# A change to a kernel

A Trainium2 kernel in Tile. Each change is traced through the code before it is run; then its result is given, and at the end why.

## The inputs

From the reference program:

~~~python
D_MODEL = 1024
BATCH = 1
SEQ = 1024
DEPTH = 1
HEAD_DIM = 64
N_Q_HEADS = 8
N_KV_HEADS = 2
Q_PER_KV = N_Q_HEADS // N_KV_HEADS
ATTN_WIDTH = N_Q_HEADS * HEAD_DIM
KV_WIDTH = N_KV_HEADS * HEAD_DIM
ROPE_PAIRS = HEAD_DIM // 4
ROPE_THETA = 10000.0
Q_BLOCK = 128
POOL_WINDOWS = (2, 4, 8, 16)
N_POOL_GROUPS = len(POOL_WINDOWS)
POOL_WIDTH = D_MODEL - ATTN_WIDTH
POOL_GROUP_DIM = POOL_WIDTH // N_POOL_GROUPS
MIX_WIDTH = ATTN_WIDTH + POOL_WIDTH
IN_WIDTH = ATTN_WIDTH + 2 * KV_WIDTH + POOL_WIDTH
D_FF = ((8 * D_MODEL // 3 + 255) // 256) * 256
GRID_W = 64
EPS = 1e-6
kernel_name = "hybrid_gqa_axialrope_multiscale_pool_swiglu"
_drawn_inputs = setup_inputs
def setup_inputs(seed: int = 0) -> dict:
    key = jax.random.key(seed)
    ks = jax.random.split(key, 14)
    f32 = jnp.float32
    def nrm(k, shape, fan_in):
        return jax.random.normal(k, shape, f32) * fan_in ** -0.5
    def gain(k, shape):
        return 1.0 + 0.05 * jax.random.normal(k, shape, f32)
    res_scale = (2 * DEPTH) ** -0.5
    return {
        "x": jax.random.normal(ks[0], (BATCH, SEQ, D_MODEL), f32),
        "norm1_g": gain(ks[1], (DEPTH, D_MODEL)),
        "w_in": nrm(ks[2], (DEPTH, D_MODEL, IN_WIDTH), D_MODEL),
        "q_norm_g": gain(ks[3], (DEPTH, HEAD_DIM)),
        "k_norm_g": gain(ks[4], (DEPTH, HEAD_DIM)),
        "pool_w": nrm(ks[5], (DEPTH, N_POOL_GROUPS, POOL_GROUP_DIM, POOL_GROUP_DIM), POOL_GROUP_DIM),
        "pool_b": 0.02 * jax.random.normal(ks[6], (DEPTH, N_POOL_GROUPS, POOL_GROUP_DIM), f32),
        "pool_scale": gain(ks[7], (DEPTH, POOL_WIDTH)),
        "w_out": nrm(ks[8], (DEPTH, MIX_WIDTH, D_MODEL), MIX_WIDTH) * res_scale,
        "norm2_g": gain(ks[9], (DEPTH, D_MODEL)),
        "w_gate": nrm(ks[10], (DEPTH, D_MODEL, D_FF), D_MODEL),
        "w_up": nrm(ks[11], (DEPTH, D_MODEL, D_FF), D_MODEL),
        "w_down": nrm(ks[12], (DEPTH, D_FF, D_MODEL), D_FF) * res_scale,
    }
def setup_inputs(seed=0):
    import zlib
    import numpy as np
    out = dict(_drawn_inputs(seed))
    spreads = {}
    factors = {'q_norm_g': 8.0, 'k_norm_g': 8.0, 'pool_b': 5.816, 'pool_scale': 2.678, 'norm2_g': 3.146}
    for name, (base, spread) in spreads.items():
        noise = np.random.default_rng([zlib.crc32(name.encode()), seed]).standard_normal(out[name].shape)
        drawn = base * np.exp(spread * noise) if base else spread * noise
        out[name] = __import__('jax').numpy.asarray(drawn.astype(out[name].dtype))
    for name, factor in factors.items():
        out[name] = (out[name] * factor).astype(out[name].dtype)
    return out
~~~

## The kernel

This version passes the check below. Parts that the changes do not touch are left out, as marked.

~~~python
from contextlib import ExitStack
import numpy as np
import concourse.bass as bass
import concourse.tile as tile
from concourse import mybir
from concourse.masks import make_identity
from concourse._compat import with_exitstack
F32 = mybir.dt.float32
F32R = mybir.dt.float32r
BF16 = mybir.dt.bfloat16
I32 = mybir.dt.int32
AF = mybir.ActivationFunctionType
ALU = mybir.AluOpType
AX = mybir.AxisListType.X
P = 128
S = 1024
D = 1024
NT = S // P
NK = D // P
HD = 64
NQ = 8
NKV = 2
AW = NQ * HD
KW = NKV * HD
PW = 512
NG = 4
WINDOWS = (2, 4, 8, 16)
FF = 2816
NF = FF // P
HALF = S // 2
GRID_W = 64
THETA = 10000.0
EPS = 1e-6
PAD = 8
EDGE = NG * 2 * PAD
NCONST = EDGE + 2 * NK + 2 * NG
PARTS = NK // 2
AHEAD = 2
NSLOT = 33
NRAW = 3
K = {
# ... lines 42 to 47 left out
KORDER = (4, 5, 6, 7, 0, 1, 2, 3)
def rope_tables():
    pairs = HD // 4
    pos = np.arange(S)
    row = (pos // GRID_W).astype(np.float32)
    col = (pos % GRID_W).astype(np.float32)
    inv = np.float32(THETA) ** (-np.arange(pairs, dtype=np.float32) / np.float32(pairs))
    ar = row[:, None] * inv[None, :]
    ac = col[:, None] * inv[None, :]
    cr, sr, cc, sc = np.cos(ar), np.sin(ar), np.cos(ac), np.sin(ac)
    cos = np.concatenate([cr, cr, cc, cc], axis=1)
    sin = np.concatenate([-sr, sr, -sc, sc], axis=1)
    return np.stack([cos, sin]).astype(np.float32)
def edge_counts():
    e = np.ones((NG, 2, PAD), np.float32)
    for g, w in enumerate(WINDOWS):
        h = w // 2
        for t in range(h):
            e[g, 0, t] = 1.0 / (t + h)
        for i in range(h - 1):
            e[g, 1, i] = 1.0 / (w - 1 - i)
    return e.reshape(-1)
def columns(v):
    return np.asarray(v).reshape(-1, P).T
def halves_swapped(v):
    return np.asarray(v).reshape(2, 2, HD // 4)[:, ::-1].reshape(-1)
def head_gains(inputs):
    rows = []
    for name in ("q_norm_g", "k_norm_g"):
        g = inputs[name][0]
        rows += [np.asarray(g), halves_swapped(g)]
    return np.ascontiguousarray(np.broadcast_to(np.concatenate(rows), (P, 4 * HD)))
def pack_constants(inputs):
    rows = np.broadcast_to(edge_counts(), (P, EDGE))
    cols = [columns(inputs[n][0]) for n in ("norm1_g", "norm2_g", "pool_b", "pool_scale")]
    return np.ascontiguousarray(np.concatenate([rows] + cols, axis=1))
class Nothing:
    def __getattr__(self, name):
        return self
    def __call__(self, *args, **kwargs):
        return self
    def __getitem__(self, key):
        return self
    def __enter__(self):
        return self
    def __exit__(self, *args):
        return False
class Job:
    def __init__(self, gen, ready, rank):
        self.gen, self.ready, self.rank, self.spec, self.done = gen, ready, rank, None, False
        self.need, self.cost, self.waits = float("inf"), 0.0, []
    def advance(self):
        self.spec = next(self.gen, None)
        self.done = self.spec is None
        if isinstance(self.spec, list):
            self.waits += [(job, self.cost) for job in self.spec]
        elif not self.done:
            self.cost += self.spec[1]
class Flow:
    LATENCY = 0.15
    DMA_LATENCY = 2.2
    DMA_RATE = 280e3
    def __init__(self, ranks, engines="ADG"):
        self.ranks, self.all, self.work = ranks, [], 0.0
        self.now = 0.0
        self.free = dict.fromkeys(engines, 0.0)
        self.jobs = []
        self.wire = 0.0
        self.held = {}
    def start(self, job):
        while isinstance(job.spec, list):
            if not all(d.done for d in job.spec):
                return float("inf")
            job.ready = max([job.ready] + [d.ready for d in job.spec])
            job.advance()
        return float("inf") if job.done else max(self.free[job.spec[0]], job.ready)
    def issue(self, limit):
        best, first = None, (float("inf"),)
# ... lines 126 to 131 left out
        at = first[-1]
# ... lines 133 to 139 left out
    def pump(self):
        while self.issue(self.now):
            pass
    def add(self, gen, after=None):
        rank = self.ranks[len(self.all)] if self.ranks else 0.0
        job = Job(gen, self.now + self.LATENCY if after is None else after, rank)
        self.all.append(job)
        job.advance()
        self.jobs.append(job)
        return job
    def finish(self, jobs):
        for job in jobs:
            while not job.done:
                if not self.issue(float("inf")) and not job.done:
                    raise RuntimeError("a job waits for one that is never issued")
            self.now = max(self.now, job.ready)
    def tensor(self, cost, *jobs):
        self.pump()
        self.finish(jobs)
        for job in jobs:
            job.need = min(job.need, self.work)
        self.now += cost
        self.work += cost
    def claim(self, name, count):
        held = self.held.setdefault(name, [])
        if len(held) >= count:
            jobs = [j for j in held if j is not None]
            job = min(jobs, key=lambda j: (not j.done, j.ready))
            self.finish([job])
            for j in (job, jobs[0]):
                j.need = min(j.need, self.work)
            held.remove(job)
        held.append(None)
    def roomier(self, a, b, count):
        def free(name):
            held = self.held.setdefault(name, [])
            if len(held) < count:
                return False, 0.0
            return min(((not j.done, j.ready) for j in held if j is not None), default=(True, float("inf")))
        return min(a, b, key=free)
    def hold(self, name, job):
        held = self.held[name]
        held[held.index(None)] = job
    def needs(self):
        for job in reversed(self.all):
            for other, before in job.waits:
                other.need = min(other.need, job.need - (job.cost - before))
        return [job.need - job.cost for job in self.all]
    def load(self, size, after=0.0):
        self.wire = max(self.wire, after) + size / self.DMA_RATE
        return self.wire + self.DMA_LATENCY
    def quicker(self, *ways):
        return min(ways, key=lambda w: self.free[w[0]] + w[1])
def act(n, extra=0.0):
    return "A", 0.1 + 0.00084 * n + extra
def dve(n):
    return "D", 0.07 + 0.00104 * n
def dve_fast(n):
    return "D", 0.07 + 0.00056 * n
def pool(n):
    return "G", 0.1 + 0.00215 * n
def pool_scale(n):
    return "G", 0.1 + 0.00098 * n
# ... lines 203 to 207 left out
):
    nc = tc.nc
    def sb(stack, name, bufs=1, side=None):
        return stack.enter_context(tc.tile_pool(name=name, bufs=bufs, side=side, reuse_waits="tile"))
# ... lines 212 to 214 left out
    ps1 = ctx.enter_context(tc.tile_pool(name="ps1", bufs=4, space=bass.MemoryType.PSUM))
    pairs = ExitStack()
    ps2 = pairs.enter_context(tc.tile_pool(name="ps2", bufs=2, space=bass.MemoryType.PSUM))
    const = sb(ctx, "const")
    small = sb(ctx, "small", bufs=2)
    ident = const.tile([P, P], F32, name="ident")
    if not isinstance(nc, Nothing):
        make_identity(nc, ident)
    warm = const.tile([P, 1], F32, name="warm")
    nc.vector.memset(warm, 0.0)
    nc.scalar.activation(warm, warm, AF.Exp)
    pk = const.tile([P, NCONST], F32, name="pk")
# ... lines 227 to 230 left out
    PASSES = ((0, 0), (0, 1), (1, 0))
    flow = Flow(ranks)
    def bank(dt=F32):
        flow.claim("b1", 4)
        return ps1.tile([P, 512], dt, tag="b1", name="b1")
    def bank2(dt=F32):
        flow.claim("b2", 2)
        return ps2.tile([P, 1024], dt, tag="b2", name="b2")
    def split(hi, lo, src, n, both=False):
        way = flow.quicker(act(n), dve_fast(n), pool_scale(n)) if both else act(n)
        yield way
        if way[0] == "A":
            nc.scalar.activation(hi, src, AF.Copy)
        elif way[0] == "D":
            nc.vector.tensor_copy(hi, src)
        else:
            nc.gpsimd.tensor_scalar(hi, src, 1.0, 1.0, op0=ALU.mult, op1=ALU.mult)
        if both:
            yield from combine(n, lo, src, hi.bitcast(F32), ALU.subtract)
        else:
            yield dve(n)
            nc.vector.tensor_tensor(lo, src, hi.bitcast(F32), op=ALU.subtract)
    def combine(n, dst, a, b, op):
        way = flow.quicker(dve(n), pool(n))
        yield way
        (nc.gpsimd if way[0] == "G" else nc.vector).tensor_tensor(dst, a, b, op=op)
    def rstd(ssq, count, n, r):
        ms = small.tile([P, n], F32, tag=f"ms{n}", name="ms")
        i = small.tile([P, n], I32, tag=f"ri{n}", name="ri")
        a = small.tile([P, n], F32, tag=f"ra{n}", name="ra")
# ... lines 261 to 274 left out
    qp = qp_pool.tile([P, NT, D], F32, name="qp")
    wk = sb(ctx, "wk", bufs=NSLOT)
    rawp = sb(ctx, "raw", bufs=NRAW)
    keys, values = ExitStack(), ExitStack()
    held = sb(values, "vv", side="right")
    vv = held.tile([P, NT, NKV, 2, HD], F32R, name="vv")
    identr = held.tile([P, P], F32R, name="identr")
    nc.vector.tensor_copy(identr, ident)
    fold = held.tile([P, 2, P], F32R, name="fold")
# ... lines 284 to 286 left out
    kT = sb(keys, "kT").tile([P, NKV, 2, S], F32R, name="kT")
    def work(dt=F32, n=D):
        return wk.tile([P, n], dt, tag="wk", name="wk")
    readers = []
    def fetch(view, src, n=D):
        raw = rawp.tile([P, n], F32, tag="raw", name="raw")
        nc.sync.dma_start(view(raw), src)
        old = readers[-NRAW] if len(readers) >= NRAW else None
        readers.append(None)
        after = 0.0 if old is None else old.ready
        return raw, flow.load(P * n * 4, after), len(readers) - 1
    def consume(token, job):
        readers[token] = job
        return job
    hs = [[[work(F32R) for _ in range(NK // 2)] for _ in range(2)] for _ in range(2)]
    def hT(a, k, c0, n):
        h, c = divmod(c0, HALF)
        o = (k % 2) * HALF + c
        return hs[a][h][k // 2][:, o:o + n]
# ... lines 306 to 321 left out
    def load_x(ts, pieces=1):
        n = D // pieces
        for t in ts:
            for i in range(pieces):
                nc.sync.dma_start(qp[:, t, i * n:(i + 1) * n], x2d[t * P:(t + 1) * P, i * n:(i + 1) * n])
                at = flow.load(P * n * 4)
                for k in range(i * n // P, (i + 1) * n // P):
                    x_at[t, k] = at
    rx = const.tile([P, NT], F32, name="rx")
    ssq1 = const.tile([P, NT], F32, name="ssq1")
    rx_job, x_turned = {}, {}
    def stats_x(ts):
        def squares():
            for t in ts:
                yield act(D, 0.1)
                nc.scalar.activation(work(), qp[:, t, :], AF.Square, accum_out=ssq1[:, t:t + 1])
            c = slice(ts[0], ts[-1] + 1)
            yield from rstd(ssq1[:, c], D, len(ts), rx[:, c])
        job = flow.add(squares(), max(x_at[t, NK - 1] for t in ts))
        for t in ts:
            rx_job[t] = job
# ... lines 343 to 345 left out
        def evacuate(hi, lo, pt, k):
            yield act(n, 0.05)
            nc.scalar.activation(hi, pt[:, :n], AF.Copy, scale=g1[:, k:k + 1])
            yield dve(n)
            nc.vector.scalar_tensor_tensor(lo, pt[:, :n], g1[:, k:k + 1], hi.bitcast(F32), op0=ALU.mult, op1=ALU.subtract)
# ... lines 351 to 372 left out
        def evacuate():
            r = rx[:, t:t + 1]
            yield [rx_job[t]]
            yield act(KW, 0.1)
            nc.scalar.activation(qp[:, t, AW:AW + KW], pk[:, 0:KW], AF.Copy, scale=r)
            pv = pk[:, KW:2 * KW].rearrange("p (h d) -> p h d", d=HD)
            hi, lo = vv[:, t, :, 0, :], vv[:, t, :, 1, :]
            yield act(KW, 0.1)
            nc.scalar.activation(hi, pv, AF.Copy, scale=r)
            yield dve(KW)
            nc.vector.scalar_tensor_tensor(lo, pv, r, hi.bitcast(F32), op0=ALU.mult, op1=ALU.subtract)
# ... lines 384 to 386 left out
    tabs = {}
    def tables(raw, gb):
        src = raw.rearrange("p (j t d) -> p j t d", j=2, d=HD)
        for i, sc in ((1, 1.0), (0, HD ** -0.5)):
            r = work().rearrange("p (j t d) -> p j t d", j=2, d=HD)
            for j in range(2):
                yield dve(512)
                nc.vector.scalar_tensor_tensor(
                    r[:, j], src[:, j], sc, gb[:, i, j, :].unsqueeze(1).to_broadcast([P, NT, HD]),
                    op0=ALU.mult, op1=ALU.mult)
            tabs[i] = r
    def load_tables():
        gb = work(n=4 * HD).rearrange("p (i j d) -> p i j d", i=2, d=HD)
        nc.sync.dma_start(gb.rearrange("p i j d -> p (i j d)"), gains)
        raw, at, tok = fetch(lambda v: v.rearrange("p (j t d) -> p j t d", j=2, d=HD), rope.rearrange("j (t p) d -> p j t d", p=P))
        return consume(tok, flow.add(tables(raw, gb), at))
    def swap_mult(dst, src, table, heads):
        q5 = src.rearrange("p (h r s e) -> p h r s e", r=2, s=2, e=E4)
        t5 = dst.rearrange("p (h r s e) -> p h r s e", r=2, s=2, e=E4)
        B = table.rearrange("p (r s e) -> p r s e", r=2, s=2)
        for s in range(2):
            yield from combine(
                heads * HD // 2, t5[:, :, :, s, :], q5[:, :, :, 1 - s, :],
                B[:, :, s, :].unsqueeze(1).to_broadcast([P, heads, 2, E4]), ALU.mult)
    def k_finish(t0, n):
        yield [kv_job[t] for t in range(t0, t0 + n)]
        ts = slice(t0, t0 + n)
        part = lambda i: qp[:, ts, AW + i * KW:AW + (i + 1) * KW]
        raw, sq, qn, t1 = (part(i) for i in range(4))
        h4 = lambda v: v.rearrange("p t (h d) -> p t h d", d=HD)
        m = n * NKV
        ssq = small.tile([P, m], F32, tag="hs", name="hs")
        r = small.tile([P, m], F32, tag="hr", name="hr")
# ... lines 420 to 427 left out
        B = tabs[1][:, 1, ts, :].rearrange("p t (r s e) -> p t r s e", r=2, s=2)
# ... lines 429 to 449 left out
            def evacuate(t, pt):
                yield act(512)
                nc.scalar.activation(
                    kT.rearrange("p h c s -> p (h c) s")[:, :, t * P:(t + 1) * P],
                    pt.bitcast(F32).rearrange("p (j s) -> p j s", s=P), AF.Copy)
# ... lines 455 to 458 left out
    def hv(v):
        return v.rearrange("p (h d) -> p h d", d=HD)
    def q_tile(t):
# ... lines 462 to 469 left out
        raw = qp[:, t, 0:AW]
        if t % 2 == 0:
            q_sums[t // 2] = [small.tile([P, 2, NQ], F32, tag=g, name=g) for g in ("qs", "qr")]
        ssq, r = q_sums[t // 2]
        def scaled():
            yield act(AW, 0.05)
            nc.scalar.activation(raw, pq, AF.Copy, scale=rx[:, t:t + 1])
            yield act(AW)
            nc.scalar.activation(pq, raw, AF.Square)
            yield dve(AW)
            nc.vector.tensor_reduce(ssq[:, t % 2], hv(pq), axis=AX, op=ALU.add)
        first = flow.add(scaled())
# ... lines 482 to 485 left out
            def root():
                yield [job for _, job in both]
                flat = lambda v: v.rearrange("p t h -> p (t h)")
                yield from rstd(flat(ssq), HD, 2 * NQ, flat(r))
# ... lines 490 to 492 left out
        yield
    def q_rotate(t, r, first):
        dst = qp[:, t, 0:AW]
        yield [first]
        w = work()
        qn, tmp = w[:, 0:AW], w[:, AW:D]
        yield from combine(AW, hv(qn), hv(dst), r.unsqueeze(2).to_broadcast([P, NQ, HD]), ALU.mult)
        yield from combine(AW, hv(dst), hv(qn), tabs[0][:, 0, t, :].unsqueeze(1).to_broadcast([P, NQ, HD]), ALU.mult)
        yield from swap_mult(tmp, qn, tabs[0][:, 1, t, :], NQ)
        yield from combine(AW, dst, dst, tmp, ALU.add)
# ... lines 503 to 505 left out
    def diagonals():
        dgs, ones = work(), work(n=P)
        nc.gpsimd.memset(ones, 1.0)
        def diagonal(t):
            yield [rx_job[t]]
            yield dve(P)
            nc.vector.tensor_scalar(dgs[:, t * P:(t + 1) * P], ident, rx[:, t:t + 1], None, op0=ALU.mult)
        dg_jobs.extend(flow.add(diagonal(t)) for t in range(NT))
        return dgs, ones
    def spread_r(dgs, ones):
        rb.append(work())
        for h in range(2):
            pr = bank()
            flow.tensor(0.86, *dg_jobs[4 * h:4 * h + 4])
            nc.tensor.matmul(pr, ones, dgs[:, h * HALF:(h + 1) * HALF], start=True, stop=True)
            def evacuate(h, pr):
                yield act(HALF)
                nc.scalar.activation(rb[0][:, h * HALF:(h + 1) * HALF], pr, AF.Copy)
            rb_jobs.append(flow.add(evacuate(h, pr)))
            flow.hold("b1", rb_jobs[-1])
# ... lines 526 to 540 left out
            def evacuate(h, pu):
                yield [rb_jobs[h]]
                yield dve(HALF)
                nc.vector.tensor_tensor(u[:, PAD + h * HALF:PAD + (h + 1) * HALF], pu, rb[0][:, h * HALF:(h + 1) * HALF], op=ALU.mult)
# ... lines 545 to 549 left out
    def windows(g, u, jobs):
# ... lines 551 to 563 left out
        for s, (c0, cn) in enumerate(((0, hw), (S - hw + 1, hw - 1))):
            if cn == 0:
                continue
            ec = small.tile([P, PAD], F32, tag="ec", name="ec")
# ... lines 568 to 573 left out
        yield from split(ph, pl, pooled, S, both=True)
    def load_pw():
        raw, at, tok = fetch(lambda v: v.rearrange("p (g d) -> p g d", d=P), pool_w[0].rearrange("g c d -> c g d"), NG * P)
        pw = work(F32R)
        return pw.rearrange("p (c g d) -> p c g d", c=2, d=P), consume(tok, flow.add(split(pw[:, 0:NG * P], pw[:, NG * P:], raw, NG * P), at))
    def pool_mix(g):
        flow.tensor(0, pooled_parts[g])
        ph, pl = us.pop(g)
        for h in range(2):
# ... lines 583 to 585 left out
            for i, (a, b) in enumerate(PASSES):
                nc.tensor.matmul(py, pw[:, a, g, :], (ph, pl)[b][:, cs], start=(i == 0), stop=(i == 2))
            def evacuate(h, py):
                yield dve(HALF)
                nc.vector.tensor_scalar(
                    qp[:, 4 * h:4 * h + 4, AW + g * P:AW + (g + 1) * P], py.rearrange("p (t s) -> p t s", s=P),
                    pb[:, g:g + 1], psc[:, g:g + 1], op0=ALU.add, op1=ALU.mult)
# ... lines 593 to 595 left out
    ssq2 = const.tile([P, 2, NT], F32, name="ssq2")
    wo, qT, pn, mix, po, pts, osb, attn_job = [], {}, {}, {}, {}, {}, {}, {}
    def load_wo():
        if len(wo) == NK:
            return
        k = len(wo)
        raw, at, tok = fetch(lambda v: v, w_out2[k * P:(k + 1) * P, :])
        hi, lo = work(F32R), work(F32R)
        wo.append((hi, lo, consume(tok, flow.add(split(hi, lo, raw, D, both=True), at))))
    def prep_q(t):
        qs = work(F32R).rearrange("p (h b d) -> p h b d", h=NQ, b=2)
        def parts():
            yield [q_job[t]]
            yield from split(qs[:, :, 0, :], qs[:, :, 1, :], qp[:, t, 0:AW].rearrange("p (h d) -> p h d", d=HD), AW, both=True)
        ready = flow.add(parts())
        dst = work(F32R)
        qT[t] = [dst]
        return ready, qs, dst
    def turn_q(t):
        ready, qs, dst = prepared[t]
        pt = bank2(F32R)
        flow.tensor(0.43, ready)
        for j in range(8):
            nc.tensor.transpose(pt[:, j * P:(j + 1) * P], qs[:, j].rearrange("p c d -> p (c d)"), identr)
        def evacuate():
            yield act(1024)
            nc.scalar.activation(dst, pt.bitcast(F32), AF.Copy)
        job = flow.add(evacuate())
        qT[t].append(job)
        flow.hold("b2", job)
    def prep_mix(t):
        mix[t] = [work(F32R).rearrange("p (k s) -> p k s", s=P) for _ in range(2)]
        def parts():
            yield list(mix_ready)
            yield from split(mix[t][0][:, 4:8, :].rearrange("p g s -> p (g s)"), mix[t][1][:, 4:8, :].rearrange("p g s -> p (g s)"), qp[:, t, AW:D], PW, both=True)
        attn_job[t] = [flow.add(parts())]
    sbank = {}
    def score_part(t, kv, i):
# ... lines 634 to 643 left out
        sm = small.tile([P, 1], F32, tag="sm", name="sm", bufs=4)
        def weigh():
            nm = small.tile([P, 1], F32, tag="nm", name="nm", bufs=4)
            yield dve(S)
            nc.vector.tensor_reduce(nm, s, axis=AX, op=ALU.max, negate=True)
            yield act(S, 0.15)
            nc.scalar.activation(pe, s, AF.Exp, bias=nm, accum_out=sm)
        def normalise(first):
            yield [first]
            rs = small.tile([P, 1], F32, tag="rsm", name="rsm", bufs=4)
            yield dve(1)
            nc.vector.reciprocal(rs, sm)
            yield pool_scale(S)
            nc.gpsimd.tensor_scalar(pe, pe, rs, 1.0, op0=ALU.mult, op1=ALU.mult)
        first = flow.add(weigh())
        flow.hold("b2", first)
        pn[t, h] = pe, flow.add(normalise(first))
    def trans(t, kv, c):
        pt = bank()
        for j in range(4):
            pe, job = pn[t, 4 * kv + j]
            flow.tensor(0.107, job)
            nc.tensor.transpose(pt[:, j * P:(j + 1) * P], pe[:, c * P:(c + 1) * P], ident)
        ps = work(F32R).rearrange("p (b s) -> p b s", b=2)
        job = flow.add(split(ps[:, 0], ps[:, 1], pt, 512))
        flow.hold("b1", job)
        pts[t, kv, c] = ps, job
    def av(t, kv, c):
        if c == 0:
            po[t, kv] = bank()
        vt = vv[:, c, kv].rearrange("p c d -> p (c d)")
        ps, job = pts.pop((t, kv, c))
        flow.tensor(0.43, job)
        for b in range(2):
            nc.tensor.matmul(po[t, kv], vt, ps[:, b], start=(c == 0 and b == 0), stop=(c == NT - 1 and b == 1))
        if c == NT - 1:
            o = work(F32R).rearrange("p (b s) -> p b s", b=2)
            osb[t, kv] = o, flow.add(split(o[:, 0], o[:, 1], po[t, kv], 512))
    def folded(t, kv):
        o, job = osb.pop((t, kv))
        pf = po.pop((t, kv))
        flow.tensor(0.43, job)
        for i, (j, b) in enumerate(((0, 0), (0, 1), (1, 0), (1, 1))):
            nc.tensor.matmul(pf[:, 0:2 * P], fold[:, j], o[:, b].rearrange("p (i j s) -> p i j s", j=2, s=P)[:, :, j, :], start=(i == 0), stop=(i == 3))
        m = [mix[t][b][:, 2 * kv:2 * kv + 2, :].rearrange("p g s -> p (g s)") for b in range(2)]
        job = flow.add(split(m[0], m[1], pf[:, 0:2 * P], 256))
        flow.hold("b1", job)
        attn_job[t].append(job)
    x2_job = {}
    class OutProj:
        def __init__(self, t, c, rows=None):
            self.t, self.c, self.i = t, c, 0
            self.cs = slice(c * 512, (c + 1) * 512)
            self.rows = rows
        def run(self, n):
            for _ in range(min(n, NK - self.i)):
                k = KORDER[self.i]
                if self.i == 0:
                    self.py = bank()
                    if self.rows is None:
                        self.xr, at, self.tok = fetch(lambda v: v, x2d[self.t * P:(self.t + 1) * P, self.cs], 512)
                    else:
                        self.xr, self.tok = self.rows[0][:, self.cs], self.rows[2]
                j = attn_job[self.t]
                flow.tensor(0.648, wo[k][2], *(j[:1] if k >= 4 else j[1 + k // 2:2 + k // 2]))
                for i, (a, b) in enumerate(PASSES):
                    nc.tensor.matmul(self.py, mix[self.t][a][:, k, :], wo[k][b][:, self.cs], start=(self.i == 0 and i == 0), stop=(self.i == NK - 1 and i == 2))
                self.i += 1
                if self.i == NK:
                    job = flow.add(self.close())
                    flow.hold("b1", job)
                    x2_job[self.t, self.c] = consume(self.tok, flow.add(self.squares(job)))
        def close(self):
            t = self.t
            yield dve(512)
            nc.vector.tensor_tensor(qp[:, t, self.cs], self.py, self.xr, op=ALU.add)
        def squares(self, job):
            yield [job]
            yield act(512, 0.1)
            nc.scalar.activation(self.xr, qp[:, self.t, self.cs], AF.Square, accum_out=ssq2[:, self.c, self.t:self.t + 1])
    def run(gen):
        for _ in gen:
            pass
    def weave(tiles, ts=None):
        turns = turn_x(ts) if ts else None
        for i, b in enumerate([b for g in [kv_tile(t) for t in tiles] for b in [g] * NK]):
            next(b, None)
            if turns and i % len(tiles) == 0:
                next(turns, None)
    units = [(t, kv) for t in range(NT) for kv in range(NKV)]
    parts = 8 * len(units)
    made = [0]
    prepared = {}
    def score_to(p):
        while made[0] <= min(p, parts - 1):
            m = made[0]
            t, i = divmod(m, 16)
            if i == K["next_prep"] and t + 1 < NT:
                prepared[t + 1] = prep_q(t + 1)
            score_part(*units[m // 8], m % 8)
            made[0] += 1
            if i == K["next_turn"] and t + 1 < NT:
                turn_q(t + 1)
    h2, x2n, x2n_job = {}, {}, {}
    late = {}
    def open_ffn():
        late["ps"] = ctx.enter_context(tc.tile_pool(name="ps3", bufs=4, space=bass.MemoryType.PSUM))
        late["ring"] = sb(ctx, "ring", bufs=AHEAD + 1)
    def open_silu():
        late["half"] = sb(ctx, "half", bufs=7, side="right")
        late["sums"] = work()
    def any_bank():
        name = flow.roomier("b1", "b3", 4)
        flow.claim(name, 4)
        return (ps1 if name == "b1" else late["ps"]).tile([P, 512], F32, tag=name, name=name), name
    def after(jobs):
        yield jobs
    def pieces(dt=F32R):
        return work(dt).rearrange("p (b s) -> p b s", b=2)
    def split_after(t, src, *waits):
        yield list(waits)
        yield from split(t[:, 0], t[:, 1], src, 512, both=True)
    def norm_rows(t0, n):
        r = small.tile([P, n], F32, tag="hr", name="hr")
        def scales():
            yield [x2_job[t, c] for t in range(t0, t0 + n) for c in range(2)]
            sq = small.tile([P, n], F32, tag="hs", name="hs")
            yield dve(1)
            nc.vector.tensor_tensor(sq, ssq2[:, 0, t0:t0 + n], ssq2[:, 1, t0:t0 + n], op=ALU.add)
            yield from rstd(sq, D, n, r)
        def scaled(first, i):
            yield [first]
            way = flow.quicker(act(D, 0.1), dve_fast(D), pool_scale(D))
            yield way
            dst, src, sc = x2n[t0 + i], qp[:, t0 + i, :], r[:, i:i + 1]
            if way[0] == "A":
                nc.scalar.activation(dst, src, AF.Copy, scale=sc)
            elif way[0] == "D":
                nc.vector.tensor_scalar(dst, src, sc, None, op0=ALU.mult)
            else:
                nc.gpsimd.tensor_scalar(dst, src, sc, 1.0, op0=ALU.mult, op1=ALU.mult)
        first = flow.add(scales())
        for i in range(n):
            x2n[t0 + i] = work()
            x2n_job[t0 + i] = flow.add(scaled(first, i))
    def turn_h(h, k):
        pt, name = any_bank()
        for i in range(4):
            flow.tensor(0.107, x2n_job[4 * h + i])
            nc.tensor.transpose(pt[:, i * P:(i + 1) * P], x2n[4 * h + i][:, k * P:(k + 1) * P], ident)
        dst = pieces()
        def evacuate():
            yield act(512, 0.05)
            nc.scalar.activation(dst[:, 0], pt, AF.Copy, scale=g2[:, k:k + 1])
            yield dve(512)
            nc.vector.scalar_tensor_tensor(dst[:, 1], pt, g2[:, k:k + 1], dst[:, 0].bitcast(F32), op0=ALU.mult, op1=ALU.subtract)
        h2[h, k] = dst, flow.add(evacuate())
        return pt, name, h2[h, k][1]
    def spare():
        i = late.setdefault("n", 0)
        late["n"] += 1
        if i % 2 == 0:
            late["spare"] = pieces(F32)
        return late["spare"][:, i % 2]
    t_split = {}
    def sums_of(i, p12, n12, job12, p22, n22, job22):
        j = i + PARTS
        t1, t2, t3, t4 = (spare() for _ in range(4))
        a, b = h2[0, i][0], h2[0, j][0]
        f32 = lambda v: v.bitcast(F32)
        def scaled():
            yield act(512, 0.05)
            nc.scalar.activation(t3, p12, AF.Copy, scale=g2[:, i:i + 1])
        def fused(dst, pt, k, minus, *waits):
            yield list(waits)
            yield dve(512)
            nc.vector.scalar_tensor_tensor(dst, pt, g2[:, k:k + 1], minus, op0=ALU.mult, op1=ALU.subtract)
        def then(dst, x, y, op, *waits):
            yield list(waits)
            yield from combine(512, dst, x, y, op)
        j1 = flow.add(fused(t1, p12, i, f32(a[:, 0]), job12, h2[0, i][1]))
        j3 = flow.add(scaled())
        flow.hold(n12, flow.add(after([j1, j3])))
        j1 = flow.add(then(t1, t1, f32(a[:, 1]), ALU.subtract, j1))
        j2 = flow.add(fused(t2, p22, j, t1, job22, j1))
        j3 = flow.add(fused(t3, p22, j, t3, job22, j3))
        flow.hold(n22, flow.add(after([j2, j3])))
        j4 = flow.add(then(t4, f32(b[:, 0]), t2, ALU.subtract, j2, h2[0, j][1]))
        j4 = flow.add(then(t4, t4, f32(b[:, 1]), ALU.add, j4))
        earlier = [job for p in range(2 * (i // 2)) for job in t_split[p]] if i < 3 else t_split[2]
        t_split[i] = []
        for name, t, job in (("T1", t1, j1), ("T2", t2, j2), ("T3", t3, j3), ("T4", t4, j4)):
            if name == "T4" and i == PARTS - 1:
                last_sum.append((t, job, earlier))
                continue
            dst = pieces()
            h2[name, i] = dst, flow.add(split_after(dst, t, job, *earlier))
            t_split[i].append(h2[name, i][1])
    last_sum = []
    def split_last(after):
        t, job, earlier = last_sum[0]
        dst = pieces()
        h2["T4", PARTS - 1] = dst, flow.add(split_after(dst, t, job, after, *earlier))
    def moving(name, i):
        if name[0] == "T":
            return h2[name, i]
        return h2[int(name[2]) - 1, i + NK // 2 * (int(name[1]) - 1)]
    STEADY = ("A11", "S1", "A12", "S2", "S3", "S4", "A22")
    FIRST = ("A11", "A12", "A21", "A22", "A11")
    blocks = [(kind, i) for i in range(NF // 2) for kind in "gu"]
    stream = [(b, name) for b in range(len(blocks)) for name in (FIRST if b == 0 else STEADY)]
    raws, ready, done = {}, [], {}
    at_step, steps, hooks_down = [0], {}, {}
    def fetch_half(b, j):
        if b < len(blocks) and len(raws.setdefault(b, [])) == j:
            kind, p = blocks[b]
            raws[b].append(fetch(
                lambda v: v.rearrange("p (k n) -> p k n", n=2 * P),
                (w_gate2 if kind == "g" else w_up2)[j * HALF:(j + 1) * HALF, 2 * p * P:2 * (p + 1) * P].rearrange("(k p) n -> p k n", p=P)))
    def make_operand(b, name):
        for j in range(2):
            fetch_half(b, j)
        (r0, at0, tok0), (r1, at1, tok1) = raws[b]
        r = [v.rearrange("p (k n) -> p k n", n=2 * P) for v in (r0, r1)]
        tile_ = late["ring"].tile([P, 2, PARTS, P], F32R, tag="ring", name="ring")
        hi, lo = tile_[:, 0], tile_[:, 1]
        a11, a21 = r[0][:, 0:PARTS, 0:P], r[0][:, 0:PARTS, P:]
        a12, a22 = r[1][:, 0:PARTS, 0:P], r[1][:, 0:PARTS, P:]
        n = PARTS * P
        made = done.setdefault(b, {})
        def third():
            yield [made["A11"]]
            yield from combine(n, a11, a11, a21, ALU.subtract)
        if name == "S1":
            made["sub"] = flow.add(third(), max(at0, flow.now + flow.LATENCY))
        def parts():
            src = {"A11": a11, "A12": a12, "A22": a22, "S3": a11}.get(name, a21)
            if name == "S3":
                yield [made["sub"]]
            elif name == "S1":
                yield [made["sub"]]
                yield from combine(n, a21, a21, a22, ALU.add)
            elif name == "S2":
                yield [made["sub"], made["S1"]]
                yield from combine(n, a21, a22, a11, ALU.subtract)
            elif name == "S4":
                yield [made["S2"]]
                yield from combine(n, a21, a12, a21, ALU.subtract)
            yield from split(hi, lo, src, n, both=True)
        job = flow.add(parts(), max(at0, at0 if name in ("A11", "S3") else at1, flow.now + flow.LATENCY))
        made[name] = job
        if name not in ("A12", "A22"):
            consume(tok0, job)
        if name not in ("A11", "S3"):
            consume(tok1, job)
        return tile_, job
    def prepare(n):
        while len(ready) < min(n, len(stream)):
            ready.append(make_operand(*stream[len(ready)]))
    def operand(name):
        n = at_step[0]
        for h in steps.pop(name, ()):
            h()
        assert stream[n][1] == name
        prepare(n + AHEAD + 1)
        at_step[0] += 1
        return ready[n]
    def product(bank_, w, name, start=True, stop=True):
        for i in range(PARTS):
            x, job = moving(name, i)
            flow.tensor(0.64, w[1], job)
            for j, (a, b) in enumerate(PASSES):
                nc.tensor.matmul(bank_, w[0][:, a, i], x[:, b], start=(start and i == 0 and j == 0), stop=(stop and i == PARTS - 1 and j == 2))
    silu, gated, g_job, users = {}, {}, {}, []
    def emit(b, q, psum, name, plus, *waits):
        kind, p = blocks[b]
        f, h = 2 * p + int(q[0]) - 1, int(q[1]) - 1
        if kind == "g":
            s = late["half"].tile([P, HALF], F32, tag="half", name="silu")
            def first():
                yield list(waits)
                if plus is None:
                    yield act(512)
                    nc.scalar.activation(s, psum, AF.Silu)
                else:
                    yield dve(512)
                    nc.vector.tensor_tensor(s, psum, plus, op=ALU.add)
            def second(job):
                yield [job]
                if plus is not None:
                    yield act(512)
                    nc.scalar.activation(s, s, AF.Silu)
            job = flow.add(first())
            silu[q] = s, flow.add(second(job))
        else:
            if q == "11":
                hi, lo = (lambda t: (t[:, 0], t[:, 1]))(pieces())
            else:
                hi, lo = (late["half"].tile([P, HALF], F32R, tag="half", name="g") for _ in range(2))
            gated[f, h] = hi, lo
            s, sjob = silu[q]
            def first():
                yield list(waits)
                yield dve(512)
                nc.vector.tensor_tensor(psum, psum, plus, op=ALU.add)
                yield [sjob]
                yield dve(512)
                nc.vector.tensor_tensor(s, psum, s, op=ALU.mult)
            def second(job):
                yield [job]
                yield from split(hi, lo, s, 512, both=True)
            job = flow.add(first())
            g_job[f, h] = flow.add(second(job))
        flow.hold(name, job)
        return job
    def copied(dst, psum, *waits):
        def gen():
            yield list(waits)
            yield act(512)
            nc.scalar.activation(dst, psum, AF.Copy)
        return flow.add(gen())
    def added(dst, a, psum, *waits):
        def gen():
            yield list(waits)
            yield dve(512)
            nc.vector.tensor_tensor(dst, psum, a, op=ALU.add)
        return flow.add(gen())
    def block(b, hooks):
        steps.update(hooks)
        u, x = late["sums"][:, 0:HALF], late["sums"][:, HALF:]
        def bank_of(name, moving_name):
            py, held = any_bank()
            product(py, operand(name), moving_name)
            return py, held
        b1, n1 = bank_of("A11", "B11")
        j1 = copied(u, b1, *users)
        flow.hold(n1, j1)
        b5, n5 = bank_of("S1", "T1")
        b2, n2 = bank_of("A12", "B21")
        e11 = emit(b, "11", b2, n2, u, j1)
        b6, n6 = bank_of("S2", "T2")
        j2 = added(u, u, b6, e11)
        flow.hold(n6, j2)
        j3 = added(x, u, b5, j2, *users)
        flow.hold(n5, j3)
        b7, n7 = bank_of("S3", "T3")
        j4 = added(u, u, b7, j3)
        e22 = emit(b, "22", b7, n7, x, j4)
        b3, n3 = bank_of("S4", "B22")
        e12 = emit(b, "12", b3, n3, x, j3)
        b4, n4 = bank_of("A22", "T4")
        users[:] = [e22, e12, emit(b, "21", b4, n4, u, j4)]
    def plain_tile(f, h, *fills):
        py, name = any_bank()
        for i, (n, fill) in enumerate(fills):
            prepare(n + 1)
            product(py, ready[n], f"B{stream[n][1][2]}{h + 1}", start=i == 0, stop=i == 1)
            prepare(fill)
        return emit(0, f"{f + 1}{h + 1}", py, name, None)
    wd, wd_raw = {}, {}
    def fetch_wd(f):
        wd_raw[f] = fetch(lambda v: v, w_down2[f * P:(f + 1) * P, :])
    def split_wd(f, c):
        raw, at, tok = wd_raw[f]
        t = pieces()
        wd[f, c] = t, consume(tok, flow.add(split(t[:, 0], t[:, 1], raw[:, c * 512:(c + 1) * 512], 512, both=True), at))
    def down(p, last):
        rows = (4, 5, 6, 7, 0, 1, 2, 3)
        for c in range(2):
            cs = slice(c * 512, (c + 1) * 512)
            banks = {}
            parts = [(t, f) for f in ((1, 0) if c == 0 else (0, 1)) for t in rows[:2]] + [(t, f) for t in rows[2:6] for f in range(2)] + [(t, f) for f in range(2) for t in rows[6:]]
            for n, (t, f) in enumerate(parts):
                start, stop = t not in banks, t in banks
                if start:
                    banks[t] = any_bank()
                py, name = banks[t]
                w, job = wd[2 * p + f, c]
                h, o = divmod(t * P, HALF)
                flow.tensor(0.64, job, g_job[2 * p + f, h])
                for i, (a, b) in enumerate(PASSES):
                    nc.tensor.matmul(py, gated[2 * p + f, h][a][:, o:o + P], w[:, b], start=(start and i == 0), stop=(stop and i == 2))
                if stop:
                    job = added(qp[:, t, cs], qp[:, t, cs], py)
                    flow.hold(name, job)
                    if last:
                        flow.finish([job])
                        nc.sync.dma_start(out2d[t * P:(t + 1) * P, cs], qp[:, t, cs])
                if n == 13 and c == 0:
                    split_wd(2 * p + 1, 1)
                for h in hooks_down.pop((c, n), ()):
                    h()
    def take_w(i):
        g = order[i]
        wus[g] = load_w(AW + 2 * KW + g * P, P, NK)
    def at(key, step):
        return K[key].count(step)
    ordered = tc.manual_schedule(engines=None)
    ordered.__enter__()
    nc.sync.dma_start(pk, packed)
    load_x([0], K["pieces"])
    wkv = load_w(AW, 2 * KW, 4, apart=True)
    load_x(range(1, NT))
    groups = K["groups"]
    run(turn_x(groups[0]))
    kf, tab_job = [], None
    for i, ts in enumerate(groups):
# ... lines 1051 to 1054 left out
        if i == K["tables"]:
            tab_job = load_tables()
        if i > 0 and ts[0] >= 4 and not kf:
            kf.append(flow.add(k_finish(0, 4)))
        weave(ts, groups[i + 1] if i + 1 < len(groups) else None)
    kf.append(flow.add(k_finish(4, 4)))
    pw, pw_job = load_pw()
# ... lines 1062 to 1064 left out
    for i, g in enumerate(order):
        for _ in pool_group(g):
            if at("spread", step):
                spread_r(dgs, ones)
            for w in range(2):
# ... lines 1070 to 1076 left out
            if step >= K["turn_k"]:
                next(kt, None)
            if at("wq", step):
                wq = load_w(0, AW, 2)
            step += 1
    step = 0
    for t in range(NT):
        for _ in q_tile(t):
            for w in range(2):
                if K["mix"][2 + w] == step:
                    run(pool_mix(order[2 + w]))
            if at("prep_q", step):
                prepared[0] = prep_q(0)
            if at("turn_q", step):
                turn_q(0)
            for _ in range(at("wo", step)):
                load_wo()
            for _ in range(at("score", step)):
                score_to(made[0])
            step += 1
# ... lines 1097 to 1100 left out
    for s in range(parts):
        (t, kv), c = units[s // 8], s % 8
        if c == 0:
            op = OutProj(t - 1, kv) if t > 0 else None
        if s + 1 < parts:
            trans(*units[(s + 1) // 8], (s + 1) % 8)
        score_to(s + K["lead"])
        if s + K["lead"] == parts:
            keys.close()
            pairs.close()
            open_ffn()
        if c == K["fold"] and s > 8:
            folded(*units[s // 8 - 1])
        if op:
            op.run(K["out"][c])
        for _ in range(at("wo2", s)):
            load_wo()
        if c == K["mix_c"] and kv == 1 and t + 1 < NT:
            prep_mix(t + 1)
        if s == parts - K["norm"]:
            norm_rows(0, 4)
            for j in range(2):
                fetch_half(0, j)
        av(t, kv, c)
    rows = fetch(lambda v: v, x2d[(NT - 1) * P:NT * P, :])
    ops = [OutProj(NT - 1, c, rows) for c in range(2)]
    prepare(AHEAD + 1)
    for i in range(6):
        for op in ops:
            op.run(1)
        if i == 1:
            folded(*units[-1])
        if i == 0:
            norm_rows(4, 3)
        if i > 1:
            flow.hold(*turn_h(0, i - 2)[1:])
    for op in ops:
        op.run(2)
    values.close()
    open_silu()
    norm_rows(7, 1)
    for k in range(4, NK):
        flow.hold(*turn_h(0, k)[1:])
    plain_tile(0, 0, (0, 4), (1, 4))
    plain_tile(1, 0, (2, 4), (3, 4))
    turned = [turn_h(1, k) for k in range(NK)]
    for i in range(PARTS):
        sums_of(i, *turned[i], *turned[i + PARTS])
    plain_tile(1, 1, (2, 5), (3, 6))
    split_last(plain_tile(0, 1, (1, 7), (4, 7)))
    at_step[0] = len(FIRST)
    def then(f, *args):
        return lambda: f(*args)
    for i in range(NF // 2):
        b = 2 * i
        up = [then(fetch_half, b + 1, 1), then(fetch_wd, 2 * i)]
        if i > 0:
            block(b, {"A11": [then(fetch_half, b + 1, 0)], "A22": up})
        else:
            for f in up:
                f()
        block(b + 1, {"S2": [then(split_wd, 2 * i, c) for c in range(2)], "A22": [then(fetch_wd, 2 * i + 1), then(split_wd, 2 * i + 1, 0)]})
        hooks_down[0, 2] = [then(fetch_half, b + 2, 0)]
        hooks_down[0, 4] = [then(fetch_half, b + 2, 1)]
        down(i, i + 1 == NF // 2)
    flow.finish(list(flow.jobs))
    ordered.__exit__(None, None, None)
    return flow
_INS = ['x', 'w_in', 'pool_w', 'w_out', 'w_gate', 'w_up', 'w_down']
_OUTS = [((1, S, D), 'float32')]
def kernel(**inputs):
    import concourse.bacc as _bacc
    from concourse.bass_utils import run_bass_kernel_spmd as _run
    nc = _bacc.Bacc("TRN2", target_bir_lowering=False, num_devices=1)
    arrays, args = {}, []
    given = [(name, np.ascontiguousarray(inputs[name])) for name in _INS]
    given += [("packed", pack_constants(inputs)), ("gains", head_gains(inputs)), ("rope", rope_tables())]
    for name, a in given:
        arrays[f"in_{name}_dram"] = a
        args.append(nc.dram_tensor(f"in_{name}_dram", a.shape, mybir.dt.from_np(a.dtype), kind="ExternalInput").ap())
    for i, (shape, dtype) in enumerate(_OUTS):
        args.append(nc.dram_tensor(f"out_{i}_dram", shape, mybir.dt.from_np(np.dtype(dtype)), kind="ExternalOutput").ap())
    best, ranks = (float("inf"), None), None
    for _ in range(K["rehearsals"]):
        flow = block_kernel(Nothing(), *[Nothing() for _ in args], ranks)
        best = min(best, (flow.now, ranks), key=lambda b: b[0])
# ... lines 1187 to 1192 left out
~~~

## The check

Each version is built for the chip and then run in the instruction-level simulator with its race detector on. The run must end, and the outputs must be finite and agree with the reference within bounds. A version can fail by a data race, a semaphore race, a deadlock, NaN or inf, wrong values, a read of memory that it has not written, or a refusal by the build. The simulator fills memory that was never written with NaN and refuses most reads of bytes that still belong to an earlier tile. Tile gives a tile its slot at its first write; tiles of one tag take their slots in the order in which the code first writes them, while other ready work may be reordered; a deadlock over slots is found when the kernel is built.

## Change 1, to the kernel above

~~~diff
--- before.py
+++ after.py
@@ -851,7 +851,7 @@
     STEADY = ("A11", "S1", "A12", "S2", "S3", "S4", "A22")
     FIRST = ("A11", "A12", "A21", "A22", "A11")
     blocks = [(kind, i) for i in range(NF // 2) for kind in "gu"]
-    stream = [(b, name) for b in range(len(blocks)) for name in (FIRST if b == 0 else STEADY)]
+    stream = [(b, name) for b in range(len(blocks)) for name in (FIRST if b < 2 else STEADY)]
     raws, ready, done = {}, [], {}
     at_step, steps, hooks_down = [0], {}, {}
     def fetch_half(b, j):
@@ -944,8 +944,9 @@
             s, sjob = silu[q]
             def first():
                 yield list(waits)
-                yield dve(512)
-                nc.vector.tensor_tensor(psum, psum, plus, op=ALU.add)
+                if plus is not None:
+                    yield dve(512)
+                    nc.vector.tensor_tensor(psum, psum, plus, op=ALU.add)
                 yield [sjob]
                 yield dve(512)
                 nc.vector.tensor_tensor(s, psum, s, op=ALU.mult)
@@ -993,13 +994,14 @@
         e12 = emit(b, "12", b3, n3, x, j3)
         b4, n4 = bank_of("A22", "T4")
         users[:] = [e22, e12, emit(b, "21", b4, n4, u, j4)]
-    def plain_tile(f, h, *fills):
+    def plain_tile(b, f, h, *fills):
         py, name = any_bank()
         for i, (n, fill) in enumerate(fills):
+            n, fill = n + b * len(FIRST), fill + b * len(FIRST)
             prepare(n + 1)
             product(py, ready[n], f"B{stream[n][1][2]}{h + 1}", start=i == 0, stop=i == 1)
             prepare(fill)
-        return emit(0, f"{f + 1}{h + 1}", py, name, None)
+        return emit(b, f"{f + 1}{h + 1}", py, name, None)
     wd, wd_raw = {}, {}
     def fetch_wd(f):
         wd_raw[f] = fetch(lambda v: v, w_down2[f * P:(f + 1) * P, :])
@@ -1141,14 +1143,13 @@
     norm_rows(7, 1)
     for k in range(4, NK):
         flow.hold(*turn_h(0, k)[1:])
-    plain_tile(0, 0, (0, 4), (1, 4))
-    plain_tile(1, 0, (2, 4), (3, 4))
+    plain_tile(0, 0, 0, (0, 4), (1, 4))
+    plain_tile(0, 1, 0, (2, 4), (3, 4))
     turned = [turn_h(1, k) for k in range(NK)]
     for i in range(PARTS):
         sums_of(i, *turned[i], *turned[i + PARTS])
-    plain_tile(1, 1, (2, 5), (3, 6))
-    split_last(plain_tile(0, 1, (1, 7), (4, 7)))
-    at_step[0] = len(FIRST)
+    plain_tile(0, 1, 1, (2, 5), (3, 6))
+    split_last(plain_tile(0, 0, 1, (1, 7), (4, 7)))
     def then(f, *args):
         return lambda: f(*args)
     for i in range(NF // 2):
@@ -1156,10 +1157,18 @@
         up = [then(fetch_half, b + 1, 1), then(fetch_wd, 2 * i)]
         if i > 0:
             block(b, {"A11": [then(fetch_half, b + 1, 0)], "A22": up})
+            block(b + 1, {"S2": [then(split_wd, 2 * i, c) for c in range(2)], "A22": [then(fetch_wd, 2 * i + 1), then(split_wd, 2 * i + 1, 0)]})
         else:
-            for f in up:
-                f()
-        block(b + 1, {"S2": [then(split_wd, 2 * i, c) for c in range(2)], "A22": [then(fetch_wd, 2 * i + 1), then(split_wd, 2 * i + 1, 0)]})
+            fetch_wd(0)
+            plain_tile(1, 0, 1, (0, 4), (1, 4))
+            plain_tile(1, 1, 1, (2, 4), (3, 4))
+            for c in range(2):
+                split_wd(0, c)
+            plain_tile(1, 1, 0, (2, 5), (3, 5))
+            fetch_wd(1)
+            split_wd(1, 0)
+            plain_tile(1, 0, 0, (1, 5), (4, 5))
+            at_step[0] = 2 * len(FIRST)
         hooks_down[0, 2] = [then(fetch_half, b + 2, 0)]
         hooks_down[0, 4] = [then(fetch_half, b + 2, 1)]
         down(i, i + 1 == NF // 2)
~~~

### Trace

1. The diff in order.
   - `stream`: blocks 0 and 1 both take the five `FIRST` operands. Indices 5 to 9 become block 1's A11, A12, A21, A22, A11, and STEADY starts at index 10.
   - `emit`, up branch: the `plus` addition into `psum` is now conditional.
   - `plain_tile`: gains `b`, offsets `n` and `fill` by 5*b, and calls `emit(b, ...)`. Touches tags `ring`, `raw`, `b1`/`b3`, `half`, `wk`.
   - Block 0 calls: pass `b`=0; the `at_step[0] = len(FIRST)` line goes.
   - Main loop, i=0: `block(1, ...)` is replaced by four `plain_tile(1, ...)` calls, with `fetch_wd`/`split_wd` between them and `at_step[0] = 10`. For i>0 the two `block` calls stay.

2. Stream indices. `plain_tile(1, 0, 1, (0, 4), (1, 4))` has n=5 (A11) with B12, then n=6 (A12) with B22. `plain_tile(1, 1, 1, ...)` takes 7 (A21) with B12 and 8 (A22) with B22. `plain_tile(1, 1, 0, ...)` takes 7 with B11 and 8 with B21. `plain_tile(1, 0, 0, (1, 5), (4, 5))` takes 6 (A12) with B21 and 9 (A11) with B11. Each quadrant gets its right two products. `block(2)` then asks `operand("A11")` at n=10, and `stream[10]` is (2, "A11"), so the assertion holds.

3. Does `ring` with three slots suffice? After block 0, operands 5 and 6 exist; 4 was read by `product` for tile (0,1). `product` 5 comes before `prepare(9)`, so 7 takes 4's slot and 8 takes 5's; 5 has no later read. In the third tile, `prepare(10)` follows `product` 7, whose second and last read that was; 9 takes its slot while 6 and 8 stay. No operand needs a slot whose last reader is queued behind it on TensorE. `operand` at n=10 prepares 10, 11 and 12 after the last reads of 6, 8 and 9. This closes.

4. Raw slots, three. Block 1's halves arrive with operand 5. `fetch_wd(0)` takes the third slot once operand 4's split has read block 0's first half, and `product` 4 already forced that issue. `fetch_wd(1)` follows `product` 8, so the second half (last read by operand 8) is free. In `down(0)`, `hooks_down[0, 2]` now really fetches block 2's first half, into the slot operand 9 has finished with. `hooks_down[0, 4]` needs wd0's slot, whose last reader is `split_wd(0, 1)`. That split was queued two tiles earlier (about 10 units of the flow's clock), and reads wd0 without needing the new DMA. No cycle appears, though `issue` is partly left out.

5. `emit` with `plus` None on the up branch. `waits` is empty, so `yield []` passes `start`; then `[sjob]` is waited. The sole operation is `tensor_tensor(s, psum, s, op=ALU.mult)` on VectorE: one PSUM input, one SBUF input, fp32 to SBUF, which is legal. `silu[q]` exists for all four quadrants from block 0. `gated` keys come out as (0,1), (1,1), (1,0), (0,0). `users` stays empty until `block(2)`, whose first write of `late["sums"]` precedes its reads. Values are sound.

6. Now tag `half`, `bufs=7`. Writers: `s` for a gate quadrant takes one tile; an up quadrant other than "11" takes two (`hi, lo`), while "11" uses `pieces()` from `wk`. The old `block(1)` emitted 11, 22, 12, 21. Counting: 4 silu; 11 needs no `half` tile and frees one, leaving 3; 22 adds two for 5, then 4; 12 makes 6, then 5; 21 makes 7, then 6. The peak is exactly 7, agreeing with the constant.

7. Does the new order fit? It is 12, 22, 21, 11.
   - Start: 4 silu tiles.
   - "12": two added, 6; its `s` is released after `split(hi, lo, s, 512, both=True)`, 5.
   - "22": two added, 7; its `s` is released, 6. Live: silu 11, silu 21, and two pairs of gated tiles.
   - "21": `hi` takes the seventh slot. `lo` is an eighth tile, and its own write reads `s`, so silu 21 cannot be released first.
   
   So `lo` of "21" has no slot until one of the seven is released.

8. Who can release one? `hi` of "21" and silu 21 are needed by that very write, and `hi` also by `down`. The gated tiles of "12" and "22" are read by `down(0)` for both `c`. The c=0 pass, after rows 4 to 7, reaches rows 0 to 3, which read `gated[1, 0]`, the pair "21" itself; c=1 lies behind that on TensorE. Those four therefore stay held. Only silu 11 remains, released after "11" multiplies into it and splits from it.

9. Can "11" run past the blocked write? Its `first` does `nc.vector.tensor_tensor(s, psum, s, op=ALU.mult)`. The job `second` of "21" is added before the eight product steps of "11" (4 of 0.64 each, twice, about 5 units), during which `flow.tensor` calls `pump`, so the `lo` subtraction is normally written before "11"'s multiply. `combine` picks VectorE at `dve(512)`, about 0.60, over `pool(512)`, about 1.20, unless VectorE is over 0.6 further behind. On VectorE the multiply of "11" sits behind `lo`: `lo` waits for silu 11, silu 11 waits for the multiply. The Trainium skill's PSUM page states that VectorE's queue is strict FIFO. The kernel runs under `tc.manual_schedule`, so the written order is meant to be kept and nothing overtakes.

10. Could `lo` land on GpSimd instead? Then VectorE could proceed to "11", and its split writes `wk` tiles; an escape would need none of that split on GpSimd. It also requires the allocator to give `lo` a slot released by code written later. `issue` is partly left out, so the exact engine cannot be fixed, but the favoured choice closes the cycle.

11. Remaining places, briefly. PSUM claims: each `plain_tile` holds its bank by `emit`'s `flow.hold`, so no bank is left unclaimed. Block 0's own emits put only the four silu tiles in `half`, so they fit.

12. Weighing. Indices, ring, raw slots and values close. The `half` pool does not: putting "11" last keeps silu 11 alive while three gated pairs are written, requiring eight tiles of seven. The expected outcome is a slot deadlock found at the build, with a GpSimd placement as the slim way out.

Verdict before the run: it deadlocks (chance of passing: 6 in 100).

### Result

The version deadlocked.

~~~text
DeadlockException: Deadlock detected!
Tile raw_5108 (needed by I-5109, InstDMACopy from kernel.py::293) is waiting for a slot of tag 'raw' (without tag= or offset=, a tile's tag is its name) of pool 'raw' (bufs=3); all of that tag's slots are held by raw_4928, raw_4984, raw_4995.
Tile g_4927 (needed by I-4946, InstTensorTensor from kernel.py::256) is waiting for a slot of tag 'half' of pool 'half' (bufs=7); all of that tag's slots are held by g_4842, g_4843, g_4880, g_4881, g_4926, silu_4583, silu_4616.
If the tiles on a line above must be live at the same time, raise bufs= for their tag or give some of them another tag.
  line 1197, in kernel: with tile.TileContext(nc) as tc:
~~~

## Trying a fix

Step 7 found it: `g_4927`, the eighth `half` tile, stalls `I-4946` in `combine`, with `silu_4583` and `silu_4616` among seven holders. `raw_5108` waits behind that stall. A repair can take block 1's "21" pair out of `half`; `wk` has room because `late["sums"]` is still unwritten.

~~~diff
--- before.py
+++ after.py
@@ -937,5 +937,5 @@
             silu[q] = s, flow.add(second(job))
         else:
-            if q == "11":
+            if q == "11" or (b == 1 and q == "21"):
                 hi, lo = (lambda t: (t[:, 0], t[:, 1]))(pieces())
             else:
~~~

`half` now goes 4, 6, 5, 7, 6, then falls through "21" and "11". The risk moves to `wk`: 12 B tiles once B12 is read, 16 T tiles, two gated pieces and three `wd` pieces make exactly 33. `late["sums"]` is first written in `block(2)`, after `down(0)` has finished with two `wd` pieces. The count closes with no slack, and the left-out order of `issue` remains the main doubt. Chance of passing: 83 in 100.

The patched version passed the check.

The run confirms that moving block 1's "21" pair to `wk` lets the build finish and the values agree; it was not run on a chip. The patch cures the fault and keeps the change whole. It gives up the spare room in `wk`: the forecast's 33 is a count from the code, which the pass fits but does not print. That `raw_5108` waits behind the `half` stall was an inference, and the pass fits it.

## Why change 1 failed

The message gives the rule: a tile waits while every slot of its tag is held, so the tiles live together under one tag must not outnumber `bufs`. Before change 1, `block(1, ...)` emitted "11" first. That quadrant took its pair through `pieces()` and freed a gate tile, which left room for the three pairs after it. Change 1 emits "11" last, so at the write of `lo` for "21" the three pairs and the gate tiles of "21" and "11" need eight slots of seven.

On a chip. The build stops while the instructions are being ordered, so no program exists and nothing reaches a chip.

The trace in hindsight. Step 7 decided it, and step 8 names what stays held. Steps 9 and 10 rest on `issue`, partly left out, for the place and engine of the `lo` subtraction; the message shows that no escape was found, but not the engine. Step 4 expected no cycle from the raw slots alone. The raw wait printed beside the `half` wait does not contradict it: the patched version passed with the raw pool untouched.

To carry over. When a change reorders the blocks that fill and free a shared tag, recount its live tiles block by block in the new order. A block that takes no slot but frees one need not come first, but the count must nowhere pass `bufs`; if it does, the order, the tag of some tiles or `bufs` has to change.
